# A change to a kernel

A Trainium2 kernel in Tile. Each change is traced through the code before it is run; then its result is given, and at the end why.

## The inputs

From the reference program:

~~~python
D_MODEL = 1024
BATCH = 1
SEQ = 256
DEPTH = 2
N_META = 16
CHUNK = 128
PAD = CHUNK
ROPE_THETA = 10000.0
EPS = 1e-6
LB_FLOOR = 1e-30
RET_HEADS = 4
RET_DK = 128
RET_DV = 256
HG_HEADS = 8
HG_DK = 128
HG_DV = 128
DA_HEADS = 8
DA_DH = 64
DA_DV = 2 * DA_DH
N_BRANCH = 3
BRANCH_WIDTH = 1024
D_FF = 2816
CONV_W = 3
Q_BLOCK = 128
MASK_VALUE = -1e30
RET_QK_W = RET_HEADS * RET_DK
RET_V_W = RET_HEADS * RET_DV
HG_K_W = HG_HEADS * HG_DK
HG_V_W = HG_HEADS * HG_DV
DA_QK_W = DA_HEADS * 2 * DA_DH
DA_V_W = DA_HEADS * DA_DV
IN_SPLITS = (RET_QK_W, RET_QK_W, RET_V_W, RET_V_W, HG_K_W, HG_K_W, HG_V_W, HG_V_W, DA_QK_W, DA_QK_W, DA_V_W, N_BRANCH * D_MODEL)
IN_WIDTH = sum(IN_SPLITS)
F32 = jnp.float32
kernel_name = 'hybrid_retention_hgrn2_diffattn_block'
_drawn_inputs = setup_inputs
def setup_inputs(seed: int = 0) -> dict:
    key = jax.random.key(seed)
    ks = jax.random.split(key, 16)
    def nrm(k, shape, scale):
        return jax.random.normal(k, shape, F32) * scale
    return {
        'x': nrm(ks[0], (BATCH, SEQ, D_MODEL), 1.0),
        'meta': nrm(ks[1], (N_META, D_MODEL), 1.0),
        'norm_mix_g': 1.0 + nrm(ks[2], (DEPTH, D_MODEL), 0.02),
        'w_in': nrm(ks[3], (DEPTH, D_MODEL, IN_WIDTH), D_MODEL ** -0.5),
        'w_branch': nrm(ks[4], (DEPTH, N_BRANCH, BRANCH_WIDTH, D_MODEL), BRANCH_WIDTH ** -0.5),
        'w_out': nrm(ks[5], (DEPTH, D_MODEL, D_MODEL), D_MODEL ** -0.5),
        'hg_lb': nrm(ks[6], (DEPTH, HG_K_W), 0.1),
        'da_lambda': nrm(ks[7], (DEPTH, 4, DA_DH), 0.1),
        'da_subln_g': 1.0 + nrm(ks[8], (DEPTH, DA_DV), 0.02),
        'norm_ffn_g': 1.0 + nrm(ks[9], (DEPTH, D_MODEL), 0.02),
        'w_ffn_in': nrm(ks[10], (DEPTH, D_MODEL, 2 * D_FF), D_MODEL ** -0.5),
        'ffn_conv_w': nrm(ks[11], (DEPTH, CONV_W, 2 * D_FF), CONV_W ** -0.5),
        'ffn_conv_b': nrm(ks[12], (DEPTH, 2 * D_FF), 0.01),
        'w_ffn_out': nrm(ks[13], (DEPTH, D_FF, D_MODEL), D_FF ** -0.5),
        'norm_final_g': 1.0 + nrm(ks[14], (D_MODEL,), 0.02),
    }
def setup_inputs(seed=0):
    import zlib
    import numpy as np
    out = dict(_drawn_inputs(seed))
    spreads = {}
    factors = {'da_subln_g': 4.753,
     'norm_ffn_g': 2.723,
     'ffn_conv_b': 5.683,
     'norm_final_g': 8.311,
     'hg_lb': 8.0}
    for name, (base, spread) in spreads.items():
        noise = np.random.default_rng([zlib.crc32(name.encode()), seed]).standard_normal(out[name].shape)
        drawn = base * np.exp(spread * noise) if base else spread * noise
        out[name] = __import__('jax').numpy.asarray(drawn.astype(out[name].dtype))
    for name, factor in factors.items():
        out[name] = (out[name] * factor).astype(out[name].dtype)
    return out
~~~

## The kernel

This version passes the check below. Parts that the changes do not touch are left out, as marked.

~~~python
import bisect
import heapq
import math
from contextlib import ExitStack
import numpy as np
import concourse.bass as bass
import concourse.tile as tile
from concourse import mybir
from concourse.bass_isa import ReduceOp
F32 = mybir.dt.float32
F32R = mybir.dt.float32r
U8 = mybir.dt.uint8
U16 = mybir.dt.uint16
AF = mybir.ActivationFunctionType
ALU = mybir.AluOpType
PSUM = bass.MemoryType.PSUM
ADD, SUB, MUL = ALU.add, ALU.subtract, ALU.mult
P = 128
DEPTH = 2
META = 16
SEQ = 256
T = META + SEQ
D = 1024
KD = D // P
FF = 2816
FK = FF // P
EPS = 1e-6
THETA = 10000.0
RET_HEADS, RET_DK = 4, 128
DA_DH = 64
MASKED = -1e30
LEVELS = (64, 32, 16, 8, 4, 2, 1)
TAIL = T - 2 * P
BANK = 512
CHUNK_TILES = 8
SLOTS = 14
RAWS, ROUNDED = 7, 5
LEAD = 6.0
MARGIN = 12.0
EARLY = 12.0
DEFER = 4
WARM = 11
MARKS = "+!*"
LATE = 3
ASIDE, LATER = 8, 6.0
AROUND = FK - 2
HOLD, PULL = 3.0, 8.0
SAFE = 1.0
SURE = 0.3
URGENT = 3
BASE = {"rq": 0, "rk": 4, "rv": 8, "rg": 16, "hq": 24, "hf": 32, "hi": 40, "hg": 48,
        "dq": 56, "dk": 64, "dv": 72, "m0": 80, "m1": 88, "m2": 96}
def _pairs(name, lo, hi):
    return [(name, j) for j in range(lo, hi)]
ORDER = (
# ... lines 56 to 74 left out
def _ktiles(name):
    return FK if name == "fo" else KD
def _ks(name):
    ks = list(range(_ktiles(name)))
    if name in BASE or name == "fi":
        return ks
    blocks = [ks[i : i + 4][::-1] for i in range(0, len(ks), 4)]
    if name == "wo":
        blocks[-1] = [5, 4, 7, 6]
    return sum(blocks, [])
# ... lines 85 to 106 left out
STREAM = sum(2 * _ktiles(n) for n, _ in ORDER if n[0] not in MARKS)
T0 = META - 2
FULL = ("rk", "rv", "hf", "hi", "dk", "dv")
def _moving(x, t0=0):
    return x.rearrange("p (two t) -> p t two", two=2)[:, t0 // 2 :, :]
def _stored(x, t0=0):
    if len(x.shape) == 2:
        return x.rearrange("p (two t) -> p two t", two=2)[:, :, t0 // 2 :]
    return x.rearrange("p a (two t) -> p a two t", two=2)[:, :, :, t0 // 2 :]
def _in_order(x):
    if len(x.shape) == 2:
        return x.rearrange("p (t two) -> p two t", two=2)
    return x.rearrange("p a (t two) -> p a two t", two=2)
def _took(columns):
    return max(0.1117, columns / 2400 + 0.0025)
def _rope_perm(d):
    out = []
    for q in range(d // 32):
        out += list(range(16 * q, 16 * q + 16))
        out += list(range(d // 2 + 16 * q, d // 2 + 16 * q + 16))
    return np.array(out)
def _columns(name, tile_):
    c = np.arange(tile_ * P, (tile_ + 1) * P)
    if name in ("rq", "rk"):
        return c[_rope_perm(128)]
    if name in ("dq", "dk"):
        p = _rope_perm(64)
        return c[np.concatenate([p, 64 + p])]
    return c
# ... lines 136 to 158 left out
def _rope_tables(d, reps):
    f = np.float32
    inv = f(THETA) ** (-np.arange(0, d, 2, dtype=f) / f(d))
    ang = np.arange(T, dtype=f)[None, :] * inv[:, None].astype(f)
    cos, sin = np.cos(ang).astype(f), np.sin(ang).astype(f)
    perm = _rope_perm(d)
    c = np.concatenate([cos, cos])[perm]
    s = np.concatenate([-sin, sin])[perm]
    return np.tile(c, (reps, 1)), np.tile(s, (reps, 1))
C_COS_R, C_SIN_R, C_COS_D, C_SIN_D, C_MASK, C_IDENT, C_OWN, C_DECT, C_FIRST, C_SUM, C_MAP, C_END = \
    np.cumsum([0, T, T, T, T, T, P, P, P, 4 * META, 4 * META, 2]).tolist()
def _constants():
# ... lines 171 to 177 left out
    lg = np.log1p(-np.exp2(-5.0 - np.arange(RET_HEADS, dtype=f))).astype(f)
    def decay(keys, queries):
        gap = (queries[None, :] - keys[:, None]).astype(f)
        d = np.exp(lg[None, :, None] * np.maximum(gap, 0)[:, None, :]) * f(RET_DK ** -0.5)
        return np.where(gap[:, None, :] >= 0, d, 0).astype(f)
# ... lines 183 to 188 left out
    hd, m, q = k[:, None] // (2 * META), k[:, None] // META % 2, k[:, None] % META
    to, key = k[None, : 4 * META] // META, k[None, : 4 * META] % META
    c[:, C_FIRST:C_SUM] = np.where((hd == to) & (key <= q), 0.0, MASKED)
    c[:, C_SUM:C_MAP] = (hd == to) & (key == q)
    c[:, C_MAP:] = np.concatenate([m == 0, m == 1], axis=1)
    def level(s, keys, queries):
        q, key = np.arange(queries)[None, :], np.arange(keys)[:, None]
        return ((key // (2 * s) == q // s) & (key % (2 * s) < s)).astype(f)
    def odd(keys, queries):
        return (np.arange(keys)[:, None] == 2 * np.arange(queries)[None, :] + 1).astype(f)
    def even(keys, queries):
        return (np.arange(keys)[:, None] == np.arange(queries)[None, :] // 2 * 2).astype(f)
    lev = np.zeros((P, 2 * 64 + 192), f)
    block = [level(s, 32, 16) for s in LEVELS[2:6]] + [odd(32, 16), even(32, 32)]
    lev[:, :112] = np.tile(np.concatenate(block, axis=1), (4, 1))
# ... lines 204 to 206 left out
S_GM, S_GF, S_LB, S_SUB, S_CW, S_CB, S_END = np.cumsum(
    [0, DEPTH * KD, DEPTH * KD, DEPTH * 8, DEPTH, DEPTH * 3 * 2 * FK, DEPTH * 2 * FK]).tolist()
L_LAM, L_END = 5 * 64, 5 * 64 + DEPTH * 4 * DA_DH
def _small(norm_mix_g, norm_ffn_g, hg_lb, da_subln_g, ffn_conv_w, ffn_conv_b):
    def feat(a):
        a = a.reshape(-1, a.shape[-1] // P, P)
        return a.transpose(2, 0, 1).reshape(P, -1)
    parts = [feat(norm_mix_g), feat(norm_ffn_g), feat(hg_lb), feat(da_subln_g),
             feat(ffn_conv_w), feat(ffn_conv_b)]
    return np.ascontiguousarray(np.concatenate(parts, axis=1))
# ... lines 217 to 231 left out
    def __init__(self, engine, run, cost, key, func):
        self.engine, self.run, self.cost, self.key, self.func = engine, run, cost, key, func
        self.tiles, self.need, self.after, self.then, self.ready, self.fed, self.due = set(), 0, [], [], 0.0, 0.0, math.inf
class _Plan:
    LAG = {"pe": 0.20, "act": 0.13, "dve": 0.12, "pool": 0.15, "sp": 2.0}
    SAME = {"pe": 0.0, "act": 0.13, "dve": 0.12, "pool": 0.1, "sp": 0.0}
    FREE = 0.05
    SHARE = 0.35
    RELOAD = 8.0
    SWITCH = 1.3
    SETS = {AF.Exp: "le", AF.Ln: "le", AF.Silu: "silu", AF.Sigmoid: "sigmoid"}
    def __init__(self, tc):
        self.tc, self.nc = tc, tc.nc
        self.ops, self.seen, self.tag, self.room, self.same = [], {}, {}, {}, {}
        self.key = 0.0
        self.group = None
        self.psum = set()
        self.main = []
    def tile(self, pool, shape, dtype, tag, bufs, name):
        t = pool.tile(shape, dtype, tag=tag, name=name, bufs=bufs)
        n = t.tensor.name
        self.seen[n] = []
        if tag in ("main", "bank", "acc"):
            self.psum.add(n)
        self.tag[n] = tag
        self.room[tag] = bufs
        return t
    def own(self, *aps):
        name = aps[0].tensor.name
        self.seen[name] = []
        for ap in aps:
            self.same[ap.tensor.name] = name
    def _span(self, ap):
        step = ap.ap[0][0]
        lo = ap.offset % step
        hi = lo + 1 + sum((n - 1) * abs(s) for s, n in ap.ap[1:])
        if ap.tensor.name in self.psum:
            lo, hi = lo // BANK * BANK, -(-hi // BANK) * BANK
        if ap.dtype == U16:
            lo, hi = lo / 2, hi / 2
        return self.same.get(ap.tensor.name, ap.tensor.name), lo, hi
# ... lines 273 to 299 left out
    def hold(self, *tiles):
        for t in tiles:
            self.ops[-1].tiles.add(t.tensor.name)
    def queue(self, first, last):
        first.need += 1
        last.then.append(first)
    def in_turn(self, ops):
        taken, last = {}, {}
        for op in ops:
            for n in sorted(op.tiles):
                tag = self.tag[n]
                if n in taken:
                    self.queue(op, taken[n])
                    continue
                taken[n] = op
                if last.get(tag, op) is not op:
                    self.queue(op, last[tag])
                last[tag] = op
    def spread(self, ops, a, b):
        total = sum(o.cost + 0.25 for o in ops)
        at = 0.0
        for o in ops:
            o.key = a + (b - a) * at / total
            at += o.cost + 0.25
# ... lines 324 to 342 left out
        def push(op):
            nonlocal count
            count += 1
            heapq.heappush(later[op.engine], (op.ready, count, op))
# ... lines 347 to 349 left out
        def start(op, t):
            want = {}
            for n in op.tiles:
                if n not in held:
                    want[self.tag[n]] = want.get(self.tag[n], 0) + 1
            op.room = 0.0
            for tag, k in want.items():
                if len(free[tag]) < k:
                    return None
                op.room = max(op.room, sorted(free[tag])[k - 1])
            return max(t, op.room)
        def rank(op, t):
            if op.engine == "pe" and op not in mains:
                if max(op.fed, op.room) + SAFE > t:
                    return math.inf
                return op.key - PULL if beside and op.fed + SURE <= t else op.key + HOLD
            if op.due - reached < URGENT:
                return op.due - 1000.0
            late = 8.0 if op.func in self.SETS and self.SETS[op.func] != tables else 0.0
            return op.key + late
# ... lines 370 to 443 left out
    def issue(self):
        order = [None] + self.order()
        with self.tc.manual_schedule():
            for op in order:
                if op is None:
                    self.nc.scalar.preload_act_table_set("natural_log_exp_and_others")
                else:
                    op.run()
class _Engine:
    def __init__(self, plan, engine, name, fixed, each):
        self.plan, self.engine, self.name, self.fixed, self.each = plan, engine, name, fixed, each
# ... lines 455 to 489 left out
class _Weights:
    def __init__(self, plan, w, act, dve, sp):
# ... lines 492 to 495 left out
        nc.alloc_sbuf_tensor("weights", [P, (RAWS + ROUNDED) * CHUNK_TILES * P], F32)
        base = nc.sbuf_base - (RAWS + ROUNDED) * size
        def place(name, i, dt):
            t = nc.alloc_sbuf_tensor_at(name, [P, CHUNK_TILES * P], dt, offset=base + i * size)
            return t.ap()
# ... lines 501 to 526 left out
    def chunk(self):
        for _ in range(CHUNK_TILES):
            self.next()
        return self.cut
def build(tc, a, depth=DEPTH, probe=None):
    with ExitStack() as ctx:
        plan = _Plan(tc)
        _trace(ctx, tc, plan, a, depth, probe or {})
        plan.issue()
    return plan
def _trace(ctx, tc, plan, a, depth, probe):
# ... lines 538 to 545 left out
    cp = ctx.enter_context(tc.tile_pool(name="cp", bufs=1))
    sp = ctx.enter_context(tc.tile_pool(name="sp", bufs=SLOTS))
    gp = ctx.enter_context(tc.tile_pool(name="gp", bufs=3))
    tp = ctx.enter_context(tc.tile_pool(name="tp", bufs=2))
    mp = ctx.enter_context(tc.tile_pool(name="mp", bufs=2, space=PSUM))
    bp = ctx.enter_context(tc.tile_pool(name="bp", bufs=2, space=PSUM))
    serial = [0]
    def new(pool_, shape, dt, tag, bufs, name):
        serial[0] += 1
        return plan.tile(pool_, shape, dt, tag, bufs, f"{name}_{serial[0]}")
    def fixed(shape, name, dt=F32):
        return new(cp, shape, dt, name, 1, name)
    def slot(name, dt=F32):
        return new(sp, [P, 4 * T], dt, "slot", SLOTS, name)
    def slot4(name, dt=F32):
        return slot(name, dt).rearrange("p (a t) -> p a t", a=4)
    def gate_tile(name):
        return new(gp, [P, KD, T], F32, "gate", 3, name)
    def temp(cols, tag, bufs=2):
        return new(tp, [P, cols], F32, tag, bufs, tag)
    def temp2(tag, bufs=2):
        return temp(2 * T, tag, bufs).rearrange("p (a t) -> p a t", a=2)
    def bank(name):
        return new(bp, [P, 512], F32, "bank", 2, name)
    def acc_bank(name):
        return new(bp, [P, 512], F32, "acc", 2, name)
    def tt(out, x, y, op):
        dve.tensor_tensor(out=out, in0=x, in1=y, op=op)
    def stt(out, x, s, y, op0, op1):
        dve.scalar_tensor_tensor(out=out, in0=x, scalar=s, in1=y, op0=op0, op1=op1)
    def ts(out, x, s1, s2, op0, op1=ALU.bypass):
        dve.tensor_scalar(out=out, in0=x, scalar1=s1, scalar2=s2, op0=op0, op1=op1)
    def pair(t, n=2):
        return t.unsqueeze(1).to_broadcast([t.shape[0], n, t.shape[1]])
    def note(name, t):
        if name in probe:
            sync.dma_start(probe[name], t)
# ... lines 583 to 601 left out
    plan.key = 18.0 + EARLY
    dve.tensor_copy(masks, once[:, :L_LAM])
    plan.key = -5.0
    def ones(value, name):
        t = fixed([P, P], name)
        pool.memset(t, value)
        return t
# ... lines 609 to 619 left out
    def x_tile(k, folded):
        return tuple(t[:, k % 4, :] for t in xs[1 if k >= 4 else 2 if folded else 0])
# ... lines 622 to 624 left out
    def lambda_init(li):
        return 0.8 - 0.6 * math.exp(-0.3 * li)
    def parameters():
# ... lines 628 to 633 left out
        tt(sm, e[:, 0], e[:, 1], ADD)
        dve.reciprocal(sm, sm)
        tt(e, e, pair(sm), MUL)
        tt(lbp[:, 0], e[:, 0], e[:, 0], SUB)
# ... lines 638 to 644 left out
        tt(pr, lp[:, :, 0, :], lp[:, :, 1, :], MUL)
        dve.tensor_reduce(out=sl, in_=pr, axis=mybir.AxisListType.X, op=ADD)
        act.activation(sl, sl, AF.Exp)
        for li in range(DEPTH):
# ... lines 649 to 653 left out
    def rsqrt(out, ms, scale=1.0):
        act.activation(out, ms, AF.Ln, bias=eps, scale=scale)
        act.activation(out, out, AF.Exp, scale=-0.5)
    class Norm:
        def __init__(self, g, first=0, adds=dve):
            self.g, self.first, self.adds = g, first, adds
            self.acc = temp2("sum", 1)[:, :, first:]
            self.rest = None
            self.folded = False
            self.pairs = 0
        def take(self, ks):
            for k in ks:
                hi, lo = (_stored(t) for t in x_tile(k, False))
                x = _in_order(h[:, k, :])
                act.activation(hi, x, AF.Identity, scale=self.g[:, k : k + 1])
                stt(lo, x, self.g[:, k : k + 1], hi.bitcast(F32), MUL, SUB)
        def square(self, ks):
            x = h[:, ks[0] : ks[-1] + 1, self.first :]
            if ks[0] == 0:
                act.activation(self.acc, x, AF.Square)
                return
            sq = temp2("two_c", 1)[:, : len(ks), self.first :]
            act.activation(sq, x, AF.Square)
            if ks[-1] == KD - 1 and len(ks) == 1:
                self.rest = sq[:, 0, :]
            else:
                acc = self.acc[:, : len(ks), :]
                self.adds.tensor_tensor(out=acc, in0=acc, in1=sq, op=ADD)
        def mean(self):
            tt(self.acc[:, 0, :], self.acc[:, 0, :], self.acc[:, 1, :], ADD)
            if self.adds is pool:
                self.ps = bank("ms")[:, self.first : T]
                pe.matmul(self.ps, ones_d, self.acc[:, 0, :], start=True, stop=True)
        def finish(self):
            if self.rest is None:
                self.mean()
            else:
                tt(self.acc[:, 0, :], self.acc[:, 0, :], self.rest, ADD)
            if self.adds is pool:
                rsqrt(rstd[:, self.first :], self.ps)
                return
            total = self.acc[:, 1, :]
            pool.partition_all_reduce(total, self.acc[:, 0, :], P, ReduceOp.add)
            rsqrt(rstd[:, self.first :], total, 1.0 / D)
# ... lines 698 to 713 left out
    def le_set():
        silus = [op for op in plan.ops if op.func == AF.Silu]
        op = plan.add("act", None, 0.0, [], [], AF.Ln)
        for before in silus:
            plan.queue(op, before)
    clock = [0.0]
    ahead = []
    def products(xs, name, j, t0=0):
# ... lines 722 to 725 left out
        tiles = turns.pop(0)
        main = lambda: new(mp, [P, 2, 512], F32, "main", 2, "main")[:, :, t0:T]
        if name == "fi" and j < AROUND and j % 2:
            ps = {j: [bank("fi")[:, t0:T], acc_bank("fi")[:, t0:T]]}
# ... lines 730 to 743 left out
            def run(o=to[i, f], wh=wh, wl=wl, hi=hi, lo=lo, first=not begun, last=left[i, f] == 0):
                nc.tensor.matmul(o, wh, hi, start=first, stop=False)
                nc.tensor.matmul(o, wh, lo, start=False, stop=False)
                nc.tensor.matmul(o, wl, hi, start=False, stop=last)
# ... lines 748 to 754 left out
    def evacuate(out, ps):
        factor = pair(rstd[:, T - ps.shape[2] :])
        if norm.folded:
            act.activation(out, ps, AF.Copy)
        elif norm.adds is pool and norm.pairs == 1:
            act.activation(out, ps, AF.Copy)
            plan.key += 2.0
            pool.tensor_tensor(out=out, in0=out, in1=factor, op=MUL)
        else:
            tt(out, ps, factor, MUL)
    def rotate(out, ps, table):
        t0 = T - ps.shape[2]
        sh = temp2("two_c", 1)[:, :, t0:]
        dve.stream_shuffle(sh, ps, mask=[(i + 16) % 32 for i in range(32)])
        tt(out, ps, pair(const[:, 2 * table * T + t0 : (2 * table + 1) * T]), MUL)
        tt(sh, sh, pair(const[:, (2 * table + 1) * T + t0 : (2 * table + 2) * T]), MUL)
        tt(out, out, sh, ADD)
    def both_tails(t, outer=None):
        dims = [list(t.ap[0]), [P, 2]] + ([outer] if outer else []) + [[1, TAIL]]
        return bass.AP(t.tensor, t.offset + P, dims)
    def split(hi, lo, x):
        act.activation(hi, x, AF.Copy)
        tt(lo, x, hi.bitcast(F32), SUB)
    def weave(hi, lo, x, t0):
        split(_stored(hi, t0), _stored(lo, t0), _in_order(x))
    def planes(name, n):
        return new(tp, [P, 4 * T], U16, "vsrc", 4, name)[:, : 2 * n].rearrange("p (i x) -> p i x", i=2)
    def to_tokens(src, vt, e):
        apart, turned = planes("apart", 4 * P), planes("turned", 4 * P)
        halves = lambda t, i: t.bitcast(U16).rearrange("p a (x two) -> p a x two", two=2)[:, :, :, i]
        top = vt if isinstance(vt, tuple) else None
        for i in range(2):
# ... lines 787 to 802 left out
    def flip(out, x):
        t = planes("turned", 2 * P)
        apart, turned = (t[:, i].rearrange("p (i x) -> p i x", i=2) for i in range(2))
        halves = lambda t, i: t.bitcast(U16).rearrange("p (x two) -> p x two", two=2)[:, :, i]
        for i in range(2):
            act.activation(apart[:, i], halves(x, i), AF.Copy)
        for i in range(2):
            sync.dma_start(turned[:, i].rearrange("p (b x) -> p b x", x=P), apart[:, i], transpose=True)
        for i in range(2):
            act.activation(halves(out, i), turned[:, i], AF.Copy)
    def tail_tokens(tails):
        vs = temp(P, "vs", 4)
        plan.key += 1.0
        flip(vs, tails)
        return vs
    def inverse(r, sq, n):
        pool.partition_all_reduce(r, sq, P, ReduceOp.add)
        rsqrt(r, r, 1.0 / n)
    def apart_values(name):
        cut = [slot(name, F32R) for _ in range(2)]
        rest = slot(name)
        return [(x[:, :BANK], x[:, BANK : 2 * BANK], rest[:, b * BANK : (b + 1) * BANK]) for b, x in enumerate(cut)]
    def two_parts(x):
        hi, lo = (new(tp, [P, T], F32R, tag, 2, tag)[:, : x.shape[1]] for tag in ("kt", "near"))
        weave(hi, lo, x, 0)
        return _moving(hi), _moving(lo)
    def thrice(o, v, ec, hi, lo, alone=False):
        wh, wl = (t[:, ec] for t in v[:2])
        def run():
            nc.tensor.matmul(o, wh, hi, start=True, stop=False)
            nc.tensor.matmul(o, wh, lo, start=False, stop=False)
            nc.tensor.matmul(o, wl, hi, start=False, stop=alone)
        plan.add("pe", run, 3 * _took(o.shape[-1]), [o], [wh, wl, hi, lo])
    def split_blocks(name, blocks, t0):
        his, los = [], []
        for x in blocks:
            hi, lo = slot4(name + "hi", F32R), slot4(name + "lo", F32R)
            weave(hi, lo, x[:, :, t0:], t0)
            his.append(hi)
            los.append(lo)
        return lambda k: (his[k // 4][:, k % 4, :], los[k // 4][:, k % 4, :])
    for li in range(depth):
        last = li == depth - 1
# ... lines 846 to 859 left out
        def ret_tail():
            q, k = (st[n][:, :, 2 * P :].unsqueeze(1).to_broadcast([P, 2, 4, TAIL]) for n in ("rq", "rk"))
            ks = temp(P, "tw")
            twice = lambda t: t.rearrange("p (e h t) -> p e h t", e=2, h=4)
            act.activation(twice(ks), k, AF.Copy)
            s1 = bank("s1")[:, :P]
# ... lines 866 to 873 left out
        def ret_head(hd):
            q, k, vt, gate = st["rq"], st["rk"], st["rvt"], st["rg"]
            if hd == 0:
# ... lines 877 to 879 left out
                weave(*st["rs"], q[:, :, t0:], t0)
                keys = slot("rs", F32R)[:, : 8 * P].rearrange("p (i h t) -> p i h t", i=2, h=4)
                split(keys[:, 0], keys[:, 1], k[:, :, :P])
                st["rs"].append(keys)
            dec = st["dec"][:, hd, :]
            s1 = bank("s1")
            a1 = temp(T + P + TAIL, "wts")
            parts = ((0, t0, t0, dec[:, t0:]), (P, P, T, dec[:, : P + TAIL]))
            hi, lo, keys = st["rs"]
            thrice(s1[:, t0:T], (keys[:, 0, hd], keys[:, 1, hd]), slice(0, P), *(_moving(x[:, hd, :], t0) for x in (hi, lo)), True)
            plan.hold(a1)
            pe.matmul(s1[:, T : 2 * T - P], k[:, hd, P : 2 * P], q[:, hd, P:], start=True, stop=True)
# ... lines 892 to 895 left out
            os = [acc_bank("ro") for _ in range(2)]
            sq = temp2("sum", 1)
            for e in range(2):
                o = os[e]
# ... lines 900 to 918 left out
        def hg_heads():
            hs = range(4)
            tail = slice(2 * P, T)
            halves = lambda t, s, end=2 * P: t[:, :, :end].rearrange("p h (n two s) -> p h n two s", two=2, s=s)
            right = lambda t, s: halves(t, s, t.shape[2])[:, :, :, 1, :]
            tokens = lambda c, t: slice(c * P + 32 * t, c * P + 32 * t + 32)
            def fill(out, mask, x):
                s = out.shape[3]
                mask = mask.rearrange("p (n s) -> p n s", s=s).unsqueeze(1).to_broadcast([P, 8, 16 // s, s])
                dve.copy_predicated(out, mask, x.rearrange("p g (n s) -> p g n s", s=s))
            def blocks(calls, outs, ins):
                def run():
                    for o, keys, x in calls:
                        nc.tensor.matmul(o, keys, x, start=True, stop=True)
                plan.add("pe", run, 0.02 * len(calls) + 0.2, outs, ins)
            class Half:
                def __init__(self, b):
                    self.b = b
                    self.k, self.q, self.total = st[f"hf{b}"], st[f"hq{b}"], st[f"he{b}"]
                def begin(self):
                    col = lambda t, hd: t[:, li, 4 * self.b + hd : 4 * self.b + hd + 1]
                    k, q, total = self.k, self.q, self.total
                    for hd in hs:
                        ts(total[:, hd, :], total[:, hd, :], col(keep, hd), col(floor, hd), MUL, ADD)
                        ts(k[:, hd, :], k[:, hd, :], col(keep, hd), None, MUL)
                    self.at = slot4("at")
                    self.kt = temp(T, "kt")[:, : 4 * 4 * TAIL].rearrange("p (l h t) -> p l h t", l=4, h=4)
                    self.qt = qt = temp(12 * TAIL, "qt")
                    self.qt1, self.qt2 = (qt[:, c : c + 64].rearrange("p (h t) -> p h t", h=4) for c in (0, 64))
                    self.qt4, self.qt8 = (qt[:, c : c + 32].rearrange("p (h t) -> p h t", h=4) for c in (128, 160))
                    self.am = temp(4 * TAIL, "am", 3)
                    self.near = temp(T, "near")[:, : 8 * 32].rearrange("p (g t) -> p g t", g=8)
                    pool.memset(self.at[:, :, :P], 0.0)
                    pool.memset(self.am, 0.0)
                    pool.memset(self.near, 0.0)
                    self.extra = slot("extra")
                    self.odd = odd = self.extra[:, : 8 * P].rearrange("p (h c t) -> p h c t", h=4, c=2)
                    act.activation(self.qt2[:, :, 8:], right(q[:, :, tail], 1)[:, :, :, 0], AF.Copy)
                    act.activation(odd[:, :, :, 64:], q[:, :, : 2 * P].rearrange("p h (c n two) -> p h c n two", c=2, two=2)[:, :, :, :, 1], AF.Copy)
                    tt(right(q, 1), right(q, 1), right(total, 1), MUL)
                    self.room, self.at0 = slot("tot"), 0
                def quarters(self, out, x):
                    return [(out[32 * t : 32 * t + 32, 2 * hd + c], self.k[:, hd, c * P + 32 * t : c * P + 32 * t + 32], x(hd, c, t))
                            for hd in hs for c in range(2) for t in range(4)]
                def calls(self, s, pl):
                    k, q, odd = self.k, self.q, self.odd
                    wide = self.wide = pl[:, 256 * self.b : 256 * self.b + 256].rearrange("p (g t) -> p g t", g=8)
                    some = self.some = pl[:, 128 * self.b : 128 * self.b + 128].rearrange("p (g t) -> p g t", g=8)
                    if s == 1:
                        return self.quarters(wide, lambda hd, c, t: q[:, hd, tokens(c, t)]), [k, q]
                    if s == 2:
                        return self.quarters(wide.rearrange("p g (two t) -> p g two t", two=2),
                                             lambda hd, c, t: odd[:, hd, c, :].rearrange("p (two t) -> p two t", two=2)[:, :, 16 * t : 16 * t + 16]), [k, odd]
                    if s < 32:
                        return self.quarters(some.rearrange("p g (n s) -> p g n s", s=s), lambda hd, c, t: right(q[:, hd : hd + 1, tokens(c, t)], s)[:, 0]), [k, q]
                    if s == 32:
                        far = self.far = some.rearrange("p (h two) t -> p h (two t)", two=2)
                        return [(far[64 * n + 32 * c : 64 * n + 32 * c + 32, hd], k[:, hd, c * P + 64 * n : c * P + 64 * n + 32],
                                 q[:, hd, c * P + 64 * n + 32 : c * P + 64 * n + 64]) for hd in hs for n in range(2) for c in range(2)], [k, q]
                    far = self.far = pl[:, : 4 * 80].rearrange("p (h t) -> p h t", h=4)
                    calls = []
                    for hd in hs:
                        keys = lambda t: k[:, hd, t : t + 32]
                        lanes = [slice(t, t + 32) for t in range(0, P, 32)]
                        calls += [(far[lanes[t], hd, :64], keys(t // 2 * P + t % 2 * 32), q[:, hd, t // 2 * P + 64 : t // 2 * P + P]) for t in range(4)]
                        calls += [(far[lanes[t], hd, 64:], keys(P + 32 * t), self.last_q[:, hd, :] if t < 2 else q[:, hd, tail]) for t in range(4)]
                    return calls, [k, q, self.last_q]
                def ahead(self, s):
                    q = self.q
                    if s == 2:
                        act.activation(self.odd[:, :, :, :64].rearrange("p h c (n s) -> p h c n s", s=2),
                                       q[:, :, : 2 * P].rearrange("p h (c n two s) -> p h c n two s", c=2, two=2, s=2)[:, :, :, :, 1, :], AF.Copy)
                    elif s == 4:
                        self.at2 = self.extra[:, 4 * TAIL : 4 * (P + 2 * TAIL)].rearrange("p (h t) -> p h t", h=4)
                        pool.memset(self.at2, 0.0)
                    elif s == 32:
                        for t in range(4):
                            here = slice(32 * t, 32 * t + 32)
                            for c, to in enumerate((self.at, self.at2)):
                                act.activation(to[here, :, here], self.near[here].rearrange("p (h c) t -> p h c t", c=2)[:, :, c, :], AF.Copy)
                    elif s == 64:
                        self.last_q = self.extra[:, : 4 * TAIL].rearrange("p (h t) -> p h t", h=4)
                        tt(self.last_q, q[:, :, tail], self.total[:, :, 3:4].to_broadcast([P, 4, TAIL]), MUL)
                def behind(self, i, s):
                    k, q, at, near, wide, total = self.k, self.q, self.at, self.near, self.wide, self.total
                    if s == 1:
                        dve.copy_predicated(near, lev[:, 80:112].unsqueeze(1).to_broadcast([P, 8, 32]), wide)
                    elif s == 2:
                        fill(right(near, 2), lev[:, 48:64], wide[:, :, :16])
                        fill(right(near, 1), lev[:, 64:80], wide[:, :, 16:])
                    elif s < 32:
                        fill(right(near, s), lev[:, 16 * (i - 2) : 16 * (i - 1)], self.some)
                    elif s == 32:
                        for n in range(2):
                            for c in range(2):
                                x = self.far[64 * n + 32 * c : 64 * n + 32 * c + 32]
                                to = (at, self.at2)[c][64 * n : 64 * n + 32, :, 64 * n + 32 : 64 * n + 64]
                                if c:
                                    act.activation(to, x, AF.Copy)
                                else:
                                    dve.tensor_copy(to, x)
                    else:
                        far = self.far
                        dve.tensor_copy(at[:64, :, 64:P], far[:64, :, :64])
                        act.activation(self.at2[:64, :, 64:P], far[64:, :, :64], AF.Copy)
                        act.activation(self.at2[:, :, P:], far[:, :, 64:], AF.Copy)
                    if s <= 8:
                        act.activation(self.kt[:, 6 - i, :, :], k[:, :, tail], AF.Copy)
                        if s == 1:
                            act.activation(self.qt1, q[:, :, tail], AF.Copy)
                        else:
                            to = {2: self.qt2[:, :, :8], 4: self.qt4, 8: self.qt8}[s]
                            act.activation(to.rearrange("p h (n s) -> p h n s", s=s), right(q[:, :, tail], s), AF.Copy)
                    end = 2 * P if s > 8 else T
                    n = end // (2 * s)
                    both = total[:, :, : 2 * n].rearrange("p h (n two) -> p h n two", two=2)
                    first = both[:, :, :, 0:1]
                    if s == 1:
                        qr = q.rearrange("p h (n two) -> p h n two", two=2)
                        tt(qr, qr, first.to_broadcast([P, 4, n, 2]), MUL)
                    else:
                        qr = halves(q, s, end)[:, :, :, 1, :]
                        tt(qr, qr, first.to_broadcast([P, 4, n, s]), MUL)
                    kl = halves(k, s, end)[:, :, :, 0, :]
                    tt(kl, kl, both[:, :, :, 1:2].to_broadcast([P, 4, n, s]), MUL)
                    self.total = self.room[:, self.at0 : self.at0 + 4 * n].rearrange("p (h n) -> p h n", h=4)
                    self.at0 += 4 * n
                    tt(self.total.unsqueeze(3), first, both[:, :, :, 1:2], MUL)
                def end(self):
                    k, q, kt, qt = self.k, self.q, self.kt, self.qt
                    pm = acc_bank("pm")
                    for i, cols in enumerate((slice(0, 128), slice(128, 192))):
                        pe.matmul(pm[:, cols], kt[:, 2 * i : 2 * i + 2].rearrange("p l h t -> p (l h t)"), qt[:, cols], start=True, stop=True)
                    amh = self.am[:64].rearrange("p (h t) -> p h t", h=4)
                    dve.copy_predicated(self.am[:64], inner[:, :64], pm[:64, :64])
                    low = pm[64:, 64:128].rearrange("p (h t) -> p h t", h=4)
                    for s, c, x in ((2, 64, low[:, :, :8]), (1, 96, low[:, :, 8:]), (4, 128, pm[:64, 128:160]), (8, 160, pm[64:, 160:192])):
                        if s > 2:
                            x = x.rearrange("p (h t) -> p h t", h=4)
                        split_q = lambda t: t.rearrange("p h (n s) -> p h n s", s=s)
                        lm = inner[:, c : c + 32].rearrange("p (h t) -> p h t", h=4)
                        dve.copy_predicated(right(amh, s), split_q(lm), split_q(x))
                    tt(q[:, :, tail], q[:, :, tail], self.total[:, :, 1:2].to_broadcast([P, 4, TAIL]), MUL)
                    for g in range(2):
                        px = bank("px")[:, : 2 * (P + TAIL)].rearrange("p (h t) -> p h t", h=2)
                        for j in range(2):
                            pe.matmul(px[:, j, :], k[:, 2 * g + j, :P], q[:, 2 * g + j, P:], start=True, stop=True)
                        act.activation(self.at[:, 2 * g : 2 * g + 2, P:], px, AF.Copy)
            two = [Half(b) for b in range(2)]
            for x in two:
                x.begin()
            for i, s in reversed(list(enumerate(LEVELS))):
                for x in two:
                    x.ahead(s)
                banks = [bank("lev") for _ in range(2 if s == 64 else 1)]
                calls, ins = [], []
                for x, pl in zip(two, banks * (3 - len(banks))):
                    mine, read = x.calls(s, pl)
                    calls += mine
                    ins += read
                blocks(calls, banks, ins)
                for x in two:
                    x.behind(i, s)
            for x in two:
                x.end()
            return [lambda x=x: hg_outputs(x.b, x.am, x.at, x.at2) for x in two]
        def hg_outputs(b, am, at, at2):
            vt = st[f"hvt{b}"]
            pt = bank("ht")[:, : 4 * TAIL]
            pe.matmul(pt, st[f"hvs{b}"], am, start=True, stop=True)
            inside = temp(4 * TAIL, "am", 3)
            act.activation(inside, pt, AF.Copy)
            for hd in range(4):
                g = st["hg"][:, 4 * b + hd, t0:]
                o = acc_bank("ho")
                ec = slice(hd * P, hd * P + P)
                thrice(o[:, t0:T], vt, ec, *two_parts(at[:, hd, t0:]))
                pe.matmul(o[:, P:T], vt[2][:, ec], at2[:, hd, :], start=False, stop=True)
                tt(o[:, 2 * P : T], o[:, 2 * P : T], inside[:, hd * TAIL : (hd + 1) * TAIL], ADD)
                sq = temp(T, "hsq", 3)
                act.activation(sq[:, t0:], o[:, t0:T], AF.Square)
                tt(g, o[:, t0:T], g, MUL)
                r = temp(T, "hr", 3)
                inverse(r[:, t0:], sq[:, t0:], P)
                tt(g, g, r[:, t0:], MUL)
        def da_first(b):
            q, k = st[f"dq{b}"], st[f"dk{b}"]
            scale = DA_DH ** -0.5
            x = temp(T + P + TAIL, "wts")
            qs, p, w = x[:, :P], x[:, P : P + 4 * META], x[:, 2 * P : 3 * P]
            nm, sm, cf = (x[:, 3 * P + i : 3 * P + i + 1] for i in range(3))
            pool.memset(qs, 0.0)
            for m in range(2):
                half = slice(64 * m, 64 * m + 64)
                act.activation(qs.rearrange("p (h m q) -> p h m q", h=4, m=2)[half, :, m, :], q[half, :, :META], AF.Copy)
            pool.memset(w, 0.0)
            turned = x[:, T : T + P]
            s = bank("ds")
            pe.matmul(s[:, : 4 * META].rearrange("p (h k) -> p h k", h=4), qs, k[:, :, :META], start=True, stop=True)
            dve.tensor_tensor_reduce(out=p, in0=s[:, : 4 * META], in1=const[:, C_FIRST:C_SUM], scale=1.0,
                                     scalar=-3e38, op0=ADD, op1=ALU.max, accum_out=nm)
            ts(nm, nm, -scale, None, MUL)
            act.activation(p, p, AF.Exp, bias=nm, scale=scale, accum_out=sm)
            dve.reciprocal(cf, sm)
            tt(cf, cf, fmap[:, li : li + 1], MUL)
            dve.tensor_reduce(out=w[:, :META], in_=p.rearrange("p (h k) -> p k h", h=4), axis=mybir.AxisListType.X, op=ADD)
            ts(w[:, :META], w[:, :META], cf, None, MUL)
            flip(turned, w)
# ... lines 1127 to 1130 left out
        def da_scores(b, heads):
            q, k = st[f"dq{b}"], st[f"dk{b}"]
            banks = [[bank("ds") for _ in range(2)], [acc_bank("ds") for _ in range(2)]]
            sb = [[temp(2 * T, tag) for tag in ("two_a", "two_b")] for _ in heads]
            tiles = ((META + P, T, 0), (META, META + P, T))
            def scores():
                for hd, ss in zip(heads, banks):
                    for q0, nk, at in tiles:
                        for m in range(2):
                            half = slice(64 * m, 64 * m + 64)
                            nc.tensor.matmul(ss[m][:, at : at + nk], q[half, hd, q0 : q0 + P], k[half, hd, :nk], start=True, stop=True)
            plan.add("pe", scores, 1.75, [x[:, : T + P + META] for ss in banks for x in ss],
                     [x[:, hd, :] for x in (q, k) for hd in heads])
            plan.hold(*sum(sb, []))
            return [(ss, p, temp(12, "dm")) for ss, p in zip(banks, sb)]
        def da_pair(b, heads):
            scale = DA_DH ** -0.5
# ... lines 1148 to 1151 left out
            for (ss, sb, _), (nm, _, _) in zip(lanes, parts):
                for i, m, cols in pairs:
                    mask = const[:, C_MASK + T - (cols.stop - cols.start) : C_MASK + T]
                    dve.tensor_tensor_reduce(out=sb[m][:, cols], in0=ss[m][:, cols], in1=mask, scale=1.0,
                                             scalar=-3e38, op0=ADD, op1=ALU.max, accum_out=nm[:, i, m : m + 1])
                ts(nm, nm, -scale, None, MUL)
            for hd, (_, sb, _), (nm, sm, cf) in zip(heads, lanes, parts):
                da_rest(b, hd, sb, nm, sm, cf, tiles)
        def da_rest(b, hd, sb, nm, sm, cf, tiles):
            vt, out = st[f"dvt{b}"], st[f"da{b}"]
            scale = DA_DH ** -0.5
            for i, (q0, nk, at) in enumerate(tiles):
                for m in range(2):
                    p = sb[m][:, at : at + nk]
                    act.activation(p, p, AF.Exp, bias=nm[:, i, m : m + 1], scale=scale, accum_out=sm[:, i, m : m + 1])
            dve.reciprocal(cf, sm)
            tt(cf[:, :, 1], cf[:, :, 1], nlam[:, li : li + 1].to_broadcast([P, 2]), MUL)
            for i, (q0, nk, at) in enumerate(tiles):
# ... lines 1170 to 1175 left out
            apart, turned = planes("apart", 3 * P), planes("turned", 3 * P)
            halves = lambda t, i: t.bitcast(U16).rearrange("p (x two) -> p x two", two=2)[:, :, i]
            for i in range(2):
                for c, n, at in ((0, 2 * P, P), (T, P, 0)):
# ... lines 1180 to 1192 left out
        def sub_norm(out, o):
            n = o.shape[1]
            sq = temp(T, "hsq", 3)[:, :n]
            act.activation(sq, o, AF.Square)
            act.activation(out, o, AF.Copy, scale=subg[:, li : li + 1])
            r = temp(T, "hr", 3)[:, :n]
            inverse(r, sq, P)
            tt(out, out, r, MUL)
        def da_tail(b):
# ... lines 1202 to 1204 left out
            w = temp(P, "tw")
            blocks = lambda t: t.rearrange("p (h t) -> p h t", t=TAIL)
            tt(blocks(w), pair(turned[:, P - TAIL : P], 8), blocks(const[:, C_OWN : C_OWN + P]), MUL)
            x = acc_bank("do")[:, :P]
# ... lines 1209 to 1214 left out
        def behind(f, until, apart=1, after=1):
            plan.group = ops = []
            rest = f()
            plan.group = None
            plan.in_turn(ops)
            mine = chains.setdefault(until[:2], [])
            mine.append((ops, after))
            if len(mine) > apart:
                before, which = mine[-1 - apart]
                plan.queue(ops[0], before[-which])
            jobs.append((until, clock[0], ops))
            return rest
        def settle(name):
            mine = [x for x in jobs if x[0] == name]
            jobs[:] = [x for x in jobs if x[0] != name]
            n = len(mine)
            for i, (_, begin, ops) in enumerate(mine):
                begin = max(begin, mine[0][1])
                span = clock[0] - MARGIN - begin
                step = span / (n + 1)
                plan.spread(ops, begin + i * step, begin + (i + 2) * step if n > 1 else begin + span)
        def block(name):
            if name not in st:
                st[name] = slot4(name)
            return st[name]
        def values(ps, vt, e):
            src = temp2("vsrc", 4)
            evacuate(src, ps)
            plan.key += 2.0
            to_tokens(src, vt, e)
            return src
        def residual():
# ... lines 1247 to 1250 left out
            for g, (t, c) in enumerate(((0, 0), (0, 1), (1, 0))):
                apart, turned = planes("apart", 4 * P), planes("turned", 4 * P)
                halves = lambda x, i: x.bitcast(U16).rearrange("p k (x two) -> p k x two", two=2)[:, :, :, i]
                for i in range(2):
                    act.activation(apart[:, i].rearrange("p (k x) -> p k x", k=4), halves(h[:, 4 * c : 4 * c + 4, META + t * P : META + (t + 1) * P], i), AF.Copy)
# ... lines 1256 to 1260 left out
        def final():
# ... lines 1262 to 1269 left out
            sq, old = st["sq"], st["old"]
            tokens = slice(META + P, T)
            plan.key = clock[0] - 1.0
            for k in range(4):
                pe.matmul(accs[1][1][:, k * P : (k + 1) * P], h[:, 4 + k, tokens], ident, is_transpose=True, start=k == 0, stop=False)
            cost = 3 * _took(BANK)
            groups = [(t, c) for t in range(2) for c in range(2)]
# ... lines 1277 to 1289 left out
                def run(o=o, wh=wh, wl=wl, gh=gh, gl=gl, first=k == 0 and not turned, end=k == FK - 1):
                    nc.tensor.matmul(o, gh, wh, start=first, stop=False)
                    nc.tensor.matmul(o, gl, wh, start=False, stop=False)
                    nc.tensor.matmul(o, gh, wl, start=False, stop=end)
# ... lines 1294 to 1314 left out
        for name, j in ORDER:
            if name == "+ret":
                behind(ret_tail, "ret", 2)
                for hd in range(RET_HEADS):
                    behind(lambda: ret_head(hd), "ret", 2)
            elif name == "+hg":
                st["hgo"] = behind(hg_heads, "hg")
            elif name in ("+hgoa", "+hgob"):
                behind(st["hgo"]["ab".index(name[4])], "hgo" + name[4])
            elif name in ("+daa", "+dab"):
                b = "ab".index(name[3])
                st[f"da{b}"] = slot4("da")
                behind(lambda: da_first(b), "da", 2)
                for g in range(2):
                    behind(lambda: da_pair(b, (2 * g, 2 * g + 1)), "da", 2, 8)
                behind(lambda: da_tail(b), "da", 2)
            elif name[0] == "!":
                settle(name[1:])
# ... lines 1333 to 1345 left out
            if name in BASE:
                lo = 0 if name in FULL else t0
                ps = products(lambda k: x_tile(k, norm.folded), name, j, lo)
                if name in ("rg", "hg", "m0", "m1", "m2"):
                    if j == 0:
# ... lines 1351 to 1418 left out
            elif name == "wo":
                hi, lo = st["yhi"], st["ylo"]
                ps = products(lambda k: (hi[k // 4][:, k % 4, :], lo[k // 4][:, k % 4, :]), name, j, t0)
                tt(h[:, both, t0:], h[:, both, t0:], ps, ADD)
                if j == 0:
# ... lines 1424 to 1428 left out
            elif name == "fi":
                ps = products(lambda k: x_tile(k, norm.folded), name, j, t0)
                first = META if last else 0
                if j % 4 == 0:
# ... lines 1433 to 1442 left out
                if not norm.folded:
                    us = temp2("two_a")[:, :, t0:]
                    if isinstance(ps, list):
                        for f in range(2):
# ... lines 1447 to 1485 left out
def kernel(**inputs):
# ... lines 1487 to 1491 left out
    for name, v in arrays.items():
        feed[f"in_{name}"] = v
        args[name] = nc.dram_tensor(f"in_{name}", v.shape, mybir.dt.from_np(v.dtype), kind="ExternalInput").ap()
    args["out"] = nc.dram_tensor("out", (P, 2 * D), F32, kind="ExternalOutput").ap()
# ... lines 1496 to 1501 left out
~~~

## The check

Each version is built for the chip and then run in the instruction-level simulator with its race detector on. The run must end, and the outputs must be finite and agree with the reference within bounds. A version can fail by a data race, a semaphore race, a deadlock, NaN or inf, wrong values, a read of memory that it has not written, or a refusal by the build. The simulator fills memory that was never written with NaN and refuses most reads of bytes that still belong to an earlier tile. Tile gives a tile its slot at its first write; tiles of one tag take their slots in the order in which the code first writes them, while other ready work may be reordered; a deadlock over slots is found when the kernel is built. The race detector takes semaphore waits and drains, with what follows from them, as order. Queue order serves between TensorE's matmuls and transposes, except in the row-tile case below; on another engine it does not order a compute instruction's write after an earlier compute instruction's read, whatever the distance. It also counts as data races, when nothing orders them, two engines on one PSUM bank and 32-partition quadrant, reads included; two matmuls from different row tiles of one tiling mode into one bank and quadrant; and two Pool instructions in which different Q7 cores both read or both write the same 16 partitions, the cores being counted from each operand's start partition. A wait on an engine's compute instruction covers its earlier compute instructions. Most reads of SBUF or PSUM bytes last written under another tensor's name are refused, padding included.

## Change 1, to the kernel above

~~~diff
--- before.py
+++ after.py
@@ -957,20 +957,22 @@
                     act.activation(odd[:, :, :, 64:], q[:, :, : 2 * P].rearrange("p h (c n two) -> p h c n two", c=2, two=2)[:, :, :, :, 1], AF.Copy)
                     tt(right(q, 1), right(q, 1), right(total, 1), MUL)
                     self.room, self.at0 = slot("tot"), 0
-                def quarters(self, out, x):
-                    return [(out[32 * t : 32 * t + 32, 2 * hd + c], self.k[:, hd, c * P + 32 * t : c * P + 32 * t + 32], x(hd, c, t))
+                def quarters(self, out, x, n=32):
+                    return [(out[32 * t : 32 * t + n, 2 * hd + c], self.k[:, hd, c * P + 32 * t : c * P + 32 * t + n], x(hd, c, t))
                             for hd in hs for c in range(2) for t in range(4)]
                 def calls(self, s, pl):
                     k, q, odd = self.k, self.q, self.odd
                     wide = self.wide = pl[:, 256 * self.b : 256 * self.b + 256].rearrange("p (g t) -> p g t", g=8)
                     some = self.some = pl[:, 128 * self.b : 128 * self.b + 128].rearrange("p (g t) -> p g t", g=8)
                     if s == 1:
-                        return self.quarters(wide, lambda hd, c, t: q[:, hd, tokens(c, t)]), [k, q]
+                        keys = k[:, :, : 2 * P].rearrange("p h (n two) -> p h n two", two=2)[:, :, :, 0]
+                        return [(wide[32 * t : 32 * t + 16, 2 * hd + c], keys[:, hd, 64 * c + 16 * t : 64 * c + 16 * t + 16], q[:, hd, tokens(c, t)])
+                                for hd in hs for c in range(2) for t in range(4)], [k, q]
                     if s == 2:
                         return self.quarters(wide.rearrange("p g (two t) -> p g two t", two=2),
                                              lambda hd, c, t: odd[:, hd, c, :].rearrange("p (two t) -> p two t", two=2)[:, :, 16 * t : 16 * t + 16]), [k, odd]
                     if s < 32:
-                        return self.quarters(some.rearrange("p g (n s) -> p g n s", s=s), lambda hd, c, t: right(q[:, hd : hd + 1, tokens(c, t)], s)[:, 0]), [k, q]
+                        return self.quarters(some.rearrange("p g (n s) -> p g n s", s=s), lambda hd, c, t: right(q[:, hd : hd + 1, tokens(c, t)], s)[:, 0], 32 - s), [k, q]
                     if s == 32:
                         far = self.far = some.rearrange("p (h two) t -> p h (two t)", two=2)
                         return [(far[64 * n + 32 * c : 64 * n + 32 * c + 32, hd], k[:, hd, c * P + 64 * n : c * P + 64 * n + 32],
@@ -1077,6 +1079,11 @@
                     calls += mine
                     ins += read
                 blocks(calls, banks, ins)
+                if s == 1:
+                    placed = temp2("sum", 1).rearrange("p a t -> p (a t)")[:, :512]
+                    dve.stream_shuffle(placed, banks[0], mask=[t // 2 for t in range(32)])
+                    for x in two:
+                        x.wide = placed[:, 256 * x.b : 256 * x.b + 256].rearrange("p (g t) -> p g t", g=8)
                 for x in two:
                     x.behind(i, s)
             for x in two:
~~~

### Trace

1. The diff, hunk by hunk.
- Hunk 1a: `quarters` gains `n`, which shortens the output partitions and the key columns of each matmul into the "lev" PSUM tile (tag "bank") from 32 to `n`.
- Hunk 1b: at `s == 1` the stationary operand becomes a stride-2 view of `k`, 16 keys, written to `wide[32t : 32t+16]`.
- Hunk 1c: for `s` in 4, 8, 16, `quarters` is called with `n = 32 - s`.
- Hunk 2: at `s == 1` a new SBUF tile `placed` (tag "sum", one slot) is written by `dve.stream_shuffle` from `banks[0]`, and `x.wide` is pointed at it.

2. Order of levels. `reversed(list(enumerate(LEVELS)))` gives (i, s) = (6,1), (5,2), (4,4), (3,8), (2,16), (1,32), (0,64). Each trip takes a fresh tile, `banks = [bank("lev") ...]`, of tag "bank" with two slots. Nothing clears it; its only writers are the matmuls in `blocks`, all `start=True, stop=True`. So `s == 1` is the first trip, with one bank that both halves share.

3. Hunk 1b, indices. `keys` has shape [P, 4, 128], entry n being token 2n. For c=0, t=0 the slice is 0:16, tokens 0, 2, ..., 30. For c=0, t=2 it is 32:48, tokens 64 to 94. For c=1, t=3 it is 112:128, tokens 224 to 254, against `tokens(1, 3)` = 224:256. These are the even keys of the same 32-token block as the queries. Do the masks want only even keys? `even` is 1 where `key == q // 2 * 2`, so only even key rows are selected through `lev[:, 80:112]`. The choice of keys matches the mask.

4. Hunk 1b, legality and footprint. The stationary operand is [128, 16] with a column step of 2 elements, all within the partition row. The output starts at partition 32t, that is 0, 32, 64 or 96. The Trainium skill, "TensorE: Matmul & The Clock Gate", says the column tile position must equal the output's start partition at those four values, which holds. All calls contract over the 128 partitions starting at 0, so they share one row tile and queue order serves. `wide` for b=0 covers columns 0:256 and for b=1 columns 256:512, with g = 2·hd + c running 0 to 7. The written set is all 512 columns, on partitions 0-15, 32-47, 64-79 and 96-111.

5. What do the other partitions hold? Partitions 16-31, 48-63, 80-95 and 112-127 get no write in this tile. The Trainium skill, "PSUM — Partial Sum Buffer", says a first matmul clears only bits over the bank and quadrants, and that bytes it does not write keep their old data. Before the change each matmul wrote 32 partitions, so four values of t covered all 128. Now half the bank, 64 partitions × 2048 bytes, is either never written or last written under an earlier "bank" tile's name, such as "ms", "s1", "ds" or "fi".

6. Hunk 2, the read. `dve.stream_shuffle(placed, banks[0], mask=[t // 2 for t in range(32)])` takes `banks[0]` whole, [128, 512]. The mask values run 0, 0, 1, 1, ..., 15, 15, so within each 32-partition group output lanes 2j and 2j+1 take lane j. Output row 2j then holds key 2j, and row 2j+1 is masked off by `even`. The data path is right. Does the instruction still read the unwritten lanes? Its input operand names all 128 partitions and all 512 columns, including 16-31 of every quadrant. The check refuses most reads of bytes last written under another tensor's name, padding included, and also of memory not written. No printed line narrows the operand or writes those lanes under this "lev" name. The read therefore covers bytes this tile does not own.

7. Hunk 2, operands and ordering. `rotate` already shows a stream shuffle from PSUM to SBUF in fp32, and here there is one PSUM input and an SBUF output, which the VectorE may use. `placed` is 512 of 2·T = 544 columns of a [128, 544] tile, fully written over [:, :512] on 128 partitions before `copy_predicated(near, lev[:, 80:112]..., wide)` reads it. Tile draws the dependencies from matmuls to shuffle and from shuffle to copy. After the change only the shuffle reads the bank at this level, and Tile's dependency from the matmuls to it keeps the two engines from colliding there. The wrapper that records the call, `__getattr__` and `call`, is left out.

8. Hunk 2, the slot. Tag "sum" has one slot, also taken by `Norm.acc` and by `sq` in `ret_head`. `placed` is released after the two `copy_predicated` calls, which need only `near` (memset in `begin`) and `lev`. No cycle shows in the printed lines. The planner's `order` and the list `ORDER` are left out, so the placement against the retention heads cannot be traced. The tag's size does not grow.

9. Hunk 1c, values. `level(s, 32, 16)` requires `key % (2s) < s`. The largest selected key is 27 for s=4, 23 for s=8 and 15 for s=16. With n = 28, 24, 16 the written rows are 0-27, 0-23 and 0-15 of each quadrant. Every selected row is written, so the values copied into `near` are unchanged.

10. Hunk 1c, the reader. `fill(right(near, s), lev[...], self.some)` ends in `dve.copy_predicated(out, mask, x.rearrange(...))`, where `self.some` is `pl[:, 128b : 128b+128]` on all 128 partitions. At s=4 rows 28-31 of each quadrant were not written under this tile's name; at s=8 rows 24-31; at s=16 rows 16-31. With two slots, those bytes were never written or were last written by an earlier "bank" tile, for example the fully written s=2 tile. The mask limits what is stored, while the source operand still spans those rows. This is the same fault as step 6, met three more times, and it stands even if a shuffle were held to read only the lanes its mask names.

11. Untouched levels. At s=2 `quarters` keeps n=32, and `calls` resets `self.wide` to the PSUM view, so all partitions are written before `fill`. At s=32 and s=64 the calls are unchanged and `far` is fully covered.

12. Weighing. The arithmetic is preserved at every level, and the new operands look legal, so a build refusal is only a small risk from the strided stationary operand or the "sum" slot. The fault certain on every schedule is the read of PSUM partitions that the current "lev" tile never wrote. It is met first at the `stream_shuffle` of `banks[0]` in layer 0 at s=1, and again at `fill` for s=4, 8 and 16. The forecast is a refused read of unwritten or stale memory.

Verdict before the run: it reads memory that it has not written, or goes out of bounds (chance of passing: 10 in 100).

### Result

The version read memory that it had not written, or went out of bounds.

~~~text
RuntimeError: Attempt to read data for psum tensor lev_64_155 (id: 11) accessed memory that's potentially conflicting with
  - warm_8_99 (line 251, 
~~~

## Trying a fix

Steps 6 and 10 found it. `lev_64_155` is likely the `s == 1` tile of tag "bank", and `warm_8_99` the earlier tile whose bytes remained beneath it. The message is cut after "line 251, ", so the reading line is not shown; the patch covers all four levels.

~~~diff
--- before.py
+++ after.py
@@ -1079,4 +1079,8 @@
                     calls += mine
                     ins += read
+                if s < 32 and s != 2:
+                    before = plan.ops[-1]
+                    dve.memset(banks[0], 0.0)
+                    plan.queue(plan.ops[-1], before)
                 blocks(calls, banks, ins)
                 if s == 1:
~~~

The memset gives every lane of the bank a value under its own "lev" name; the shorter matmuls overwrite their lanes with `start=True`, and the masks drop the zeros. The queued edge makes the planner place the memset after `before`, the op recorded just ahead of it. The left-out wrapper may not take `memset` on this engine, and the new instructions shift the plan, where slots of "bank" and "sum" could still block. Both risks look modest. Chance of passing: 77 in 100.

The patched version passed the check.

The run confirms that the zeros satisfy every read of the "lev" tiles at the four levels; nothing was run on a chip. It only quiets the check, since masks and shuffle discard those zeros. The matmuls now wait for a memset, itself held back by the `plan.queue` edge, which leans on left-out planner lines. `fill` could instead read only the written rows, quadrant by quadrant; that was not run, and it would leave the shuffle's read at `s == 1` as it is.

## Why change 1 failed

The rule comes from the check: most reads of bytes last written under another tensor's name are refused, and the shuffle's and the masked copies' are among them. Before the change, 32 rows per matmul filled all four quadrants.

The Trainium skill, "PSUM — Partial Sum Buffer", says unwritten bytes keep old, readable data. The shuffle picks lanes 0-15 and the `level` masks select only written rows, so only the checker objects.

The trace in hindsight. Steps 5 and 6 decided it, and both hold: half the partitions of the "lev" tile have no writer, and the shuffle's operand spans all 128.

The message names a "warm" tile as the earlier owner; its creation is not printed. Steps 7 and 8 leaned on the left-out `__getattr__`, `call`, `order` and `ORDER`.

The runs settle the doubts of steps 8 and 12: the build accepted the strided stationary operand and the one-slot "sum" tag. The patched version's memset also covers `s` = 4, 8 and 16, the reads of step 10; that those fail alone was not run.

To carry over. When a change shortens what is written into a fresh tile, compare the written bytes with the full input operand of every reader, masked copies and shuffles included. Bytes that a mask or a shuffle discards still need a writer under the tile's own name for this check.
